# A change to a kernel

A Trainium2 kernel in Tile. Each change is traced through the code before it is run; then its result is given, and at the end why.

## The inputs

From the reference program:

~~~python
D_MODEL = 1024
BATCH = 1
SEQ = 512
DEPTH = 1
PLE_DIM = 256
HEAD_DIM = 64
BRANCH_WIDTH = D_MODEL // 2
N_BRANCHES = 3
NSA_HEADS = BRANCH_WIDTH // HEAD_DIM
NSA_KV_GROUPS = 2
NSA_HPG = NSA_HEADS // NSA_KV_GROUPS
NSA_KV_WIDTH = NSA_KV_GROUPS * HEAD_DIM
NSA_GATE_WIDTH = 3 * NSA_HEADS
CMP_BLOCK = 32
CMP_STRIDE = 16
CMP_HIDDEN = 2 * HEAD_DIM
SEL_BLOCK = 64
SEL_TOPK = 16
WINDOW = 512
Q_BLOCK = 128
SG_GROUPS = 8
SG_CHUNK = 128
RWKV_HEADS = BRANCH_WIDTH // HEAD_DIM
DECAY_LORA = 64
AAA_LORA = 64
RK_SHIFT_WIDTH = 3 * BRANCH_WIDTH + DECAY_LORA + AAA_LORA
IN_SIZES = (BRANCH_WIDTH, 6 * NSA_KV_WIDTH, NSA_GATE_WIDTH, BRANCH_WIDTH,
            BRANCH_WIDTH, BRANCH_WIDTH, BRANCH_WIDTH,
            RK_SHIFT_WIDTH, BRANCH_WIDTH, N_BRANCHES * D_MODEL)
N_IN = 7 * BRANCH_WIDTH + 6 * NSA_KV_WIDTH + NSA_GATE_WIDTH + RK_SHIFT_WIDTH + N_BRANCHES * D_MODEL
NORM_EPS = 1e-6
LN_EPS = 1e-5
GN_EPS = 64e-5
MASK_NEG = -1e30
FORCE_BONUS = 1e4
~~~

The reference program's inputs, by name, type and shape:

~~~text
x: float32 [1, 512, 1024]
p: float32 [1, 1, 512, 256]
norm_g: float32 [1, 1024]
w_in: float32 [1, 1024, 9112]
cmp_w1: float32 [1, 2, 32, 64, 128]
cmp_w2: float32 [1, 2, 128, 64]
cmp_pe: float32 [1, 2, 32, 64]
sg_ln_g: float32 [1, 512]
sg_ln_b: float32 [1, 512]
sg_w: float32 [1, 8, 128, 128]
sg_b: float32 [1, 8, 128]
rk_mu: float32 [1, 1664]
rk_w0: float32 [1, 512]
rk_w2: float32 [1, 64, 512]
rk_a0: float32 [1, 512]
rk_a2: float32 [1, 64, 512]
rk_kk: float32 [1, 8, 64]
rk_ka: float32 [1, 8, 64]
rk_rk: float32 [1, 8, 64]
rk_lnx_g: float32 [1, 512]
rk_lnx_b: float32 [1, 512]
w_branch: float32 [1, 3, 512, 1024]
w_o: float32 [1, 1024, 1024]
ple_norm_g: float32 [1, 1024]
w_ple_gate: float32 [1, 1024, 1024]
w_ple_proj: float32 [1, 256, 1024]
final_norm_g: float32 [1024]
~~~

## The kernel

This version passes the check below. Parts that the changes do not touch are left out, as marked.

~~~python
import math
from contextlib import ExitStack
import concourse.bass as bass
import concourse.tile as tile
from concourse import mybir
from concourse.masks import make_identity
from concourse._compat import with_exitstack
F32 = mybir.dt.float32
R = mybir.dt.float32r
BF = mybir.dt.bfloat16
AF = mybir.ActivationFunctionType
OP = mybir.AluOpType
AX = mybir.AxisListType
PSUM = bass.MemoryType.PSUM
NEG = -1e30
WE, NR, NH, NL = 560, 4, 5, 5
NG = 6
XL = "GV"
XB = 4
XP = 3
KL = "V"
KCA = 3
BS = 3
BO = 1
BP = 2
PS = "VVSG"
ATT = (3, 2, 1, 0)
HOLD = (-1,) * 12 + (3, 4, 5, 6)
CH = {("nz", 3): 7, ("nz", 2): 5}
LV = (("su", 0), ("su", 1), ("sv", 0), ("sv", 1))
C0 = math.exp(-0.5)
O_NQ, O_NKC, O_NVC, O_NKS, O_NVS, O_NKW, O_NVW = 0, 512, 640, 768, 896, 1024, 1152
O_NZ, O_SU, O_SV, O_SZ, O_RS, O_RZ, O_MG = 1304, 1816, 2328, 2840, 3352, 5016, 5528
def f(ap):
    return ap.bitcast(F32)
@with_exitstack
def hybrid_kernel(ctx, tc, x, p, norm_g, w_in, cmp_w1, cmp_w2, cmp_pe, sg_ln_g, sg_ln_b, sg_w, sg_b,
# ... lines 38 to 40 left out
    V, S, G, PE, SY = nc.vector, nc.scalar, nc.gpsimd, nc.tensor, nc.sync
# ... lines 42 to 44 left out
    const = ctx.enter_context(tc.tile_pool(name="const", bufs=1))
    wp = ctx.enter_context(tc.tile_pool(name="wp", bufs=2))
    kp_ctx = ExitStack()
    keep = kp_ctx.enter_context(tc.tile_pool(name="keep", bufs=1))
    pmm = ctx.enter_context(tc.tile_pool(name="pmm", bufs=2, space=PSUM))
    def mm(o, a, b, start, stop, **kw):
        return PE.matmul(o, a, b, start=start, stop=stop, **kw).ins
    ph_ = {"l": V}
    def wload(segs, nk):
        n = sum(s[2] for s in segs)
        m = nk * n
        raw = wp.tile([128, WE], F32, tag="wr", name="wr", bufs=NR)
        h = wp.tile([128, WE], R, tag="wh", name="wh", bufs=NH)
        l = wp.tile([128, WE], R, tag="wl", name="wl", bufs=NL)
# ... lines 59 to 66 left out
    def wparts(segs, nk):
        per = WE // sum(s[2] for s in segs)
        hs, ls = [], []
        for k0 in range(0, nk, per):
            kn = min(per, nk - k0)
            h, l = wload([(w, c0, cn, k0) for w, c0, cn in segs], kn)
            for k in range(kn):
                hs.append(h[:, k, :])
                ls.append(l[:, k, :])
        return hs, ls
    ident = const.tile([128, 128], F32, name="ident")
    make_identity(nc, ident)
    identb = const.tile([128, 128], BF, name="identb")
    V.tensor_copy(identb, ident)
    trib = const.tile([128, 128], BF, name="trib")
# ... lines 82 to 84 left out
    cmask = const.tile([128, 4, 32], BF, name="cmask")
# ... lines 86 to 88 left out
    rowm = const.tile([128, 1], F32, name="rowm")
# ... lines 90 to 92 left out
    gmask = const.tile([128, 2, 64], BF, name="gmask")
# ... lines 94 to 98 left out
    smask = const.tile([128, 8, 64], BF, name="smask")
    G.memset(smask, 1.0)
    G.memset(smask[:, :, 0:1], 0.0)
    tri = const.tile([128, 128], BF, name="tri")
# ... lines 103 to 105 left out
    mhalf = const.tile([128, 32], F32, name="mhalf")
    G.memset(mhalf, -0.5)
    bones = const.tile([128, 128], BF, name="bones")
# ... lines 109 to 111 left out
    hind = const.tile([128, 4, 8], F32, name="hind")
# ... lines 113 to 116 left out
    ng8 = const.tile([8, 128], F32, name="ng8")
    ngp = const.tile([128, 8], F32, name="ngp")
    par = const.tile([128, 128], F32, name="par")
    pcol = {}
    def pc(nm, i=0, n=1):
        return par[:, pcol[nm] + i:pcol[nm] + i + n]
    hp_ctx = ExitStack()
    hp = hp_ctx.enter_context(tc.tile_pool(name="hp", bufs=1, side="right"))
    hH = hp.tile([128, 8, 512], R, name="hH")
    hL = hp.tile([128, 8, 512], R, name="hL")
    def fm_block(c0, n, evac, w=None, srcH=None, srcL=None, nk=8, pool=None):
        hs, ls = wparts([(w_in if w is None else w, c0, n)], nk)
        sH, sL = (hH, hL) if srcH is None else (srcH, srcL)
        ps = pmm.tile([128, 512], F32, tag="mm", name="mm_ps")
        for k in range(nk):
            mm(ps[:n], hs[k], sH[:, k, :], k == 0, False)
            mm(ps[:n], hs[k], sL[:, k, :], False, False)
            mm(ps[:n], ls[k], sH[:, k, :], False, k == nk - 1)
        evac(ps)
    def tm_chunk(segs, srcH, srcL, nk, evac):
        n = sum(s[2] for s in segs)
        hs, ls = wparts(segs, nk)
        for t in range(4):
            ts = slice(t * 128, (t + 1) * 128)
            ps = pmm.tile([128, 512], F32, tag="mm", name="mm_ps")
            for k in range(nk):
                mm(ps[:, :n], srcH[:, k, ts], hs[k], k == 0, False)
                mm(ps[:, :n], srcH[:, k, ts], ls[k], False, False)
                mm(ps[:, :n], srcL[:, k, ts], hs[k], False, k == nk - 1)
            evac(t, ps)
    hcp = []
    xp_ctx = ExitStack()
    xp = xp_ctx.enter_context(tc.tile_pool(name="xp", bufs=1))
    xps = xp_ctx.enter_context(tc.tile_pool(name="xps", bufs=XP, space=PSUM))
    xs_ = xp.tile([128, 4, 1024], F32, name="xs_")
    ssx = xp.tile([128, 4], F32, name="ssx")
    rsx = xp.tile([128, 4], F32, name="rsx")
# ... lines 154 to 157 left out
    pw = pw_ctx.enter_context(tc.tile_pool(name="pw", bufs=1, side="right"))
    prow = pw.tile([128, 128], F32, name="prow")
    G.memset(prow, 0.0)
    row = 0
# ... lines 162 to 180 left out
    ng_ps = xps.tile([128, 8], F32, tag="par", name="ng_ps", bufs=1)
    PE.transpose(ng_ps, ng8, ident[0:8, 0:8])
    V.tensor_copy(ngp, ng_ps)
    for t in range(4):
        ts = slice(t * 128, (t + 1) * 128)
        sqj = xp.tile([128, 1024], F32, tag="sqj", name="sqj", bufs=2)
        S.activation(sqj, xs_[:, t, :], AF.Square, accum_out=ssx[:, t:t + 1])
        V.tensor_scalar(rsx[:, t:t + 1], ssx[:, t:t + 1], 1.0 / 1024, 1e-6, op0=OP.mult, op1=OP.add)
        G.tensor_tensor(rsx[:, t:t + 1], rsx[:, t:t + 1], mhalf[:, 0:1], OP.pow)
        V.tensor_scalar(xs_[:, t, :], xs_[:, t, :], rsx[:, t:t + 1], None, op0=OP.mult)
        for a in range(2):
            ks = slice(4 * a, 4 * a + 4)
            ps = xps.tile([128, 4, 128], F32, tag="xt", name="xt_ps")
            for k in range(4):
                PE.transpose(ps[:, k, :], xs_[:, t, (4 * a + k) * 128:(4 * a + k + 1) * 128], ident)
            tg = xp.tile([128, 4, 128], F32, tag="tg", name="tg", bufs=XB)
            V.tensor_tensor(tg, ps, ngp[:, 4 * a:4 * a + 4].unsqueeze(2).to_broadcast([128, 4, 128]), OP.mult)
            hcp.append(S.copy(hH[:, ks, ts], tg).ins)
            (V if XL[a] == "V" else G).tensor_tensor(hL[:, ks, ts], tg, f(hH[:, ks, ts]), OP.subtract)
    xp_ctx.close()
    AR = keep.tile([128, 2, 4, 512], F32, name="AR")
    kt_, rt = AR[:, 0], AR[:, 1]
    vt = keep.tile([128, 4, 512], F32, name="vt")
    ph_["l"] = V if KL == "V" else G
    st_ctx = ExitStack()
    stp = st_ctx.enter_context(tc.tile_pool(name="stp", bufs=2))
    kcst = const.tile([128, 2, 2, 32], R, name="kcst")
    vcst = const.tile([128, 2, 128], R, name="vcst")
    hm = const.tile([128, 4], F32, name="hm")
# ... lines 210 to 213 left out
    cpp = cp_ctx.enter_context(tc.tile_pool(name="cpp", bufs=1))
    cps = cp_ctx.enter_context(tc.tile_pool(name="cps", bufs=1, space=PSUM))
    kc2 = cpp.tile([128, 2, 2, 512], F32, name="kc2")
# ... lines 217 to 219 left out
    for half in range(2):
        c0 = half * 256
        for kv in range(2):
            hs, ls = wkc[kv]
            ps = pmm.tile([128, 512], F32, tag="mm", name="mm_ps")
            for k in range(8):
                mm(ps[:, :256], hs[k], hH[:, k, c0:c0 + 256], k == 0, False)
                mm(ps[:, :256], hs[k], hL[:, k, c0:c0 + 256], False, False)
                mm(ps[:, :256], ls[k], hH[:, k, c0:c0 + 256], False, k == 7)
            sh = 16 if half else 0
            with tc.issue_after(hcp[-1]):
# ... lines 231 to 235 left out
    pp_ps = cps.tile([128, 128], F32, tag="par", name="par_ps")
    PE.transpose(pp_ps, prow, ident)
    V.tensor_copy(par, pp_ps)
    pw_ctx.close()
    hw = const.tile([128, 3, 4], F32, name="hw")
    V.tensor_scalar(hw[:, 0, :], pc("w0", 0, 4), 0.5, None, op0=OP.mult)
    V.tensor_scalar(hw[:, 1, :], pc("a0", 0, 4), 0.5, None, op0=OP.mult)
    V.tensor_scalar(hw[:, 2, :], pc("ka", 0, 4), 0.5, None, op0=OP.mult)
    omu = const.tile([128, 13], F32, name="omu")
    V.tensor_scalar(omu, pc("mu", 0, 13), -1.0, 1.0, op0=OP.mult, op1=OP.add)
    kam = const.tile([128, 4], F32, name="kam")
    V.tensor_scalar(kam, hw[:, 2, :], -1.0, 1.0, op0=OP.mult, op1=OP.add)
    ph_["l"] = G
    w2t = cpp.tile([128, 2, 128], F32, name="w2t")
# ... lines 250 to 253 left out
    for kv in range(2):
        w1t = cpp.tile([128, 16, 128], F32, tag="w1t", name="w1t", bufs=2)
        for lh in range(2):
            SY.dma_start(w1t[lh * 64:lh * 64 + 64], cmp_w1[0, kv, lh * 16:lh * 16 + 16].rearrange("l d h -> d l h"))
        blk = cpp.tile([128, 16, 64], F32, tag="blk", name="blk", bufs=2)
        src = kc2[:, kv].rearrange("p g (n l) -> p l (g n)", l=16)
        V.tensor_tensor(blk, src, pc("pe", kv * 16, 16).unsqueeze(2).to_broadcast([128, 16, 64]), OP.add)
        w1.append(w1t)
        bl.append(blk)
    hid = cps.tile([128, 128], F32, tag="hid", name="hid")
    for l in range(16):
        for kv in range(2):
            mm(hid[kv * 64:kv * 64 + 64], bl[kv][:, l, :], w1[kv][:, l, :], l == 0, l == 15, skip_group_check=True)
    th = cpp.tile([128, 128], F32, tag="th", name="th")
    S.activation(th, hid, AF.Tanh, scale=0.5)
    V.scalar_tensor_tensor(th, th, 1.0, hid, op0=OP.add, op1=OP.mult)
    slp2 = cps.tile([128, 128], F32, tag="slp", name="slp")
    PE.transpose(slp2, th, ident)
    for kv in range(2):
        slp = slp2[:, kv * 64:kv * 64 + 64]
        sl = cpp.tile([128, 2, 4, 32], F32, tag=f"sl{kv}", name="sl")
        if kv == 0:
            sl = sl[:, 0, 0:2, :].rearrange("p g n -> p (g n)")
            V.tensor_copy(sl, slp)
            pk = cps.tile([128, 64], F32, tag="pk", name="pk")
            mm(pk, w2t[:, 0, :], sl, True, True)
            pk2 = pk.rearrange("p (g n) -> p g n", g=2)
            S.activation(kcst[:, :, 0, :], pk2, AF.Copy, scale=0.5)
            V.scalar_tensor_tensor(kcst[:, :, 1, :], pk2, 0.5, f(kcst[:, :, 0, :]), op0=OP.mult, op1=OP.subtract)
        else:
            V.tensor_copy(sl, slp.rearrange("p (g n) -> p g n", g=2).unsqueeze(2).to_broadcast([128, 2, 4, 32]))
            for g in range(2):
                pk = cps.tile([128, 64], F32, tag="pk", name="pk")
                mm(pk, sl[:, g].rearrange("p a n -> p (a n)"), w2t[:, 1, 0:64], True, True)
                S.activation(vcst[:, g, 0:64], pk, AF.Copy, scale=0.5)
                V.scalar_tensor_tensor(vcst[:, g, 64:128], pk, 0.5, f(vcst[:, g, 0:64]),
                                       op0=OP.mult, op1=OP.subtract)
    sh_ctx = ExitStack()
    shp = sh_ctx.enter_context(tc.tile_pool(name="shp", bufs=1, side="right"))
    wla = shp.tile([128, 512], F32, name="wla")
    Sb = [shp.tile([128, 513], F32, name=f"Sb{i}") for i in range(2)]
# ... lines 295 to 297 left out
    def rs_block(b):
        def ev_s(ps):
            sb = Sb[nsb[0] % 2]
            nsb[0] += 1
            S.activation(sb[:, 1:513], ps, AF.Copy, scale=pc("mu", b))
            o = (rt, kt_, vt)[b // 4][:, b % 4, :] if b < 12 else wla
            V.scalar_tensor_tensor(o, ps, omu[:, b:b + 1], sb[:, 0:512], op0=OP.mult, op1=OP.add)
        fm_block(O_RS + 128 * b, 128, ev_s)
# ... lines 306 to 309 left out
    rp = rk_ctx.enter_context(tc.tile_pool(name="rp", bufs=1))
    Gt = rp.tile([128, 2, 4, 8, 2, 64], F32, name="Gt")
    SV = rp.tile([128, 8, 2, 4, 64], F32, name="SV")
    BKt = rp.tile([128, 8, 4, 2, 64], F32, name="BKt")
    Dt = rp.tile([128, 4, 8], F32, name="Dt")
    G.memset(SV[0:64, 0, 0], 0.0)
    G.memset(SV[64:128, 0, 1], 0.0)
    pr_ctx = ExitStack()
    pr = pr_ctx.enter_context(tc.tile_pool(name="pr", bufs=1))
    rps = pr_ctx.enter_context(tc.tile_pool(name="rps", bufs=1, space=PSUM))
    w2H = pr.tile([128, 2, 512], R, name="w2H")
    w2L = pr.tile([128, 2, 512], R, name="w2L")
    wlS = pr.tile([128, 2, 512], R, name="wlS")
    wtan = S.activation(wla[0:64], wla[0:64], AF.Tanh).ins
    for i, src in ((0, rk_w2), (1, rk_a2)):
        a, o = (slice(0, 64), slice(64, 128)) if i == 0 else (slice(64, 128), slice(0, 64))
        w2r = pr.tile([128, 520], F32, tag="t", name="w2r", bufs=9)
        SY.dma_start(w2r[0:64, 0:512], src[0])
        SY.dma_start(w2r[64:128, 0:512], src[0])
        with tc.issue_after(wtan):
            S.copy(w2H[:, i, :], w2r[:, 0:512])
        V.tensor_tensor(w2L[:, i, :], w2r[:, 0:512], f(w2H[:, i, :]), OP.subtract)
        S.copy(wlS[a, i, :], wla[a])
        V.tensor_tensor(wlS[o, i, :], wla[a], f(wlS[a, i, :]), OP.subtract)
    ss_ps = rps.tile([128, 4, 8], F32, tag="g", name="ss_ps", bufs=2)
    sqs = []
    for q in range(4):
        sq = pr.tile([128, 520], F32, tag="t", name="sq", bufs=9)
        S.activation(sq[:, 0:512], kt_[:, q, :], AF.Square, scale=pc("kk", q))
        sqs.append(sq)
    for t in range(4):
        for q in range(4):
            for u in range(2):
                mm(ss_ps[u * 64:u * 64 + 64, t, :], sqs[q][:, t * 128 + u * 64:t * 128 + u * 64 + 64], hind[:, q, :],
                   q == 0, q == 3, skip_group_check=True)
    rin = pr.tile([128, 4, 8], F32, name="rin")
    V.tensor_scalar(rin, ss_ps, 1e-24, None, op0=OP.max)
    G.tensor_tensor(rin, rin, mhalf.rearrange("p (a b) -> p a b", b=8), OP.pow)
    hi = pr.tile([128, 4, 128], R, name="hi")
    rT = pr.tile([128, 512], R, name="rT")
    V.memset(f(hi), 0.0)
    V.memset(f(rT), 0.0)
    hi_ps = rps.tile([8, 4, 128], F32, tag="g", name="hi_ps", bufs=2)
    for q in range(4):
        PE.transpose(hi_ps[:, q, :], hind[:, q, :], ident)
    S.copy(hi[0:8], hi_ps)
    S.copy(hi[32:40], hi_ps)
    rT_ps = rps.tile([8, 512], F32, tag="g", name="rT_ps", bufs=2)
    for t in range(4):
        PE.transpose(rT_ps[:, t * 128:(t + 1) * 128], rin[:, t, :], ident)
    S.copy(rT[0:8], rT_ps)
    V.tensor_tensor(rT[32:40], rT_ps, f(rT[0:8]), OP.subtract)
    for q in range(4):
        rs_block(q)
        rs_block(8 + q)
        ps = rps.tile([128, 4, 128], F32, tag="y0", name="v_ps")
        for t in range(4):
            PE.transpose(ps[:, t, :], vt[:, q, t * 128:(t + 1) * 128], ident)
        for u in range(2):
            S.copy(SV[64:128, u:8:2, 0, q], ps[u * 64:u * 64 + 64, :, 0:64])
            S.copy(SV[0:64, u:8:2, 1, q], ps[u * 64:u * 64 + 64, :, 64:128])
        def tl(nm, shape=(128, 520)):
            a = pr.tile([128, 520], F32, tag="t", name=nm, bufs=9)
            return a[:, 0:512] if shape[1] == 520 else a.rearrange("p (c t) -> p c t", t=65)
        zw = rps.tile([128, 512], F32, tag="ch", name="zw", bufs=2)
        mm(zw, w2H[:, 0, q * 128:(q + 1) * 128], wlS[:, 0, :], True, False)
        mm(zw, w2L[:, 0, q * 128:(q + 1) * 128], wlS[:, 0, :], False, True)
        sig = tl("sig")
        S.activation(sig, zw, AF.Tanh, scale=0.5, bias=hw[:, 0, q:q + 1])
        V.tensor_scalar(sig, sig, 0.5, 0.5, op0=OP.mult, op1=OP.add)
# ... lines 380 to 386 left out
        S.activation(E2, cum, AF.Exp, scale=C0)
        G.tensor_copy(Dt[:, q, :], E1[:, :, 64])
        za = rps.tile([128, 512], F32, tag="ch", name="za", bufs=2)
        mm(za, w2H[:, 1, q * 128:(q + 1) * 128], wlS[:, 1, :], True, False)
        mm(za, w2L[:, 1, q * 128:(q + 1) * 128], wlS[:, 1, :], False, True)
        ta = tl("ta")
        S.activation(ta, za, AF.Tanh, scale=0.5, bias=hw[:, 1, q:q + 1])
        m1 = tl("m1")
        V.tensor_scalar(m1, ta, hw[:, 2, q:q + 1], kam[:, q:q + 1], op0=OP.mult, op1=OP.add)
        V.tensor_scalar(ta, ta, 0.5, 0.5, op0=OP.mult, op1=OP.add)
        ri = rps.tile([128, 512], F32, tag="ch", name="ri", bufs=2)
        mm(ri, hi[:, q, :], rT, True, True)
        kkn = tl("kkn")
        V.scalar_tensor_tensor(kkn, kt_[:, q, :], pc("kk", q), ri, op0=OP.mult, op1=OP.mult)
        V.tensor_tensor(m1, kt_[:, q, :], m1, OP.mult)
        v3 = lambda a: a.rearrange("p (c t) -> p c t", t=64)
        V.scalar_tensor_tensor(v3(kt_[:, q, :]), v3(kkn), -1.0, E1[:, :, 0:64], op0=OP.mult, op1=OP.mult)
        V.tensor_tensor(kkn, kkn, ta, OP.mult)
        bk = pr.tile([128, 8, 3, 64], F32, tag="bk", name="bk")
        V.tensor_tensor(bk[:, :, 1, :], v3(m1), v3(E2), OP.mult)
        V.tensor_tensor(bk[:, :, 0, :], v3(kkn), v3(E2), OP.mult)
        S.copy(bk[64:128, :, 2, :], bk[64:128, :, 0, :])
        G.tensor_tensor(m1, rt[:, q, :], m1, OP.mult)
        V.tensor_tensor(v3(rt[:, q, :]), v3(rt[:, q, :]), E1[:, :, 1:65], OP.mult)
        bor = pr.tile([128, 128], F32, tag="bor", name="bor")
        V.tensor_scalar(bor, bones, pc("rk", q), None, op0=OP.mult)
        bo = rps.tile([128, 512], F32, tag="g", name="bo", bufs=2)
        mm(bo, bor, m1, True, True)
        V.tensor_tensor(vt[:, q, :], bo, vt[:, q, :], OP.mult)
        for c0 in (0, 4):
            gps = [rps.tile([128, 4, 2, 64], F32, tag="g", name="g_ps", bufs=2) for e in range(2)]
            for c in range(c0, c0 + 4):
                cs = slice(c * 64, c * 64 + 64)
                for e in range(2):
                    r0 = e * 64
                    st = bk[r0:r0 + 64, c, e:e + 2, :].rearrange("p s t -> p (s t)")
                    mm(gps[e][:, c - c0], st, AR[r0:r0 + 64, :, q, cs], True, True)
            for e in range(2):
                V.tensor_tensor(Gt[:, e, q, c0:c0 + 4], gps[e],
                                gmask.unsqueeze(1).to_broadcast([128, 4, 2, 64]), OP.mult)
        for c0 in (0, 4):
            ps = rps.tile([128, 4, 128], F32, tag="y1", name="bk_ps")
            for c in range(c0, c0 + 4):
                PE.transpose(ps[:, c - c0, :], bk[:, c, 0:2].rearrange("p s t -> p (s t)"), ident)
            S.copy(BKt[:, c0:c0 + 4, q, 0, :], ps[:, :, 0:64])
            S.copy(BKt[0:64, c0:c0 + 4, q, 1, :], ps[64:128, :, 64:128])
# ... lines 433 to 436 left out
    iv = ch_ctx.enter_context(tc.tile_pool(name="iv", bufs=1))
    rps = ch_ctx.enter_context(tc.tile_pool(name="rps2", bufs=1, space=PSUM))
    XT = iv.tile([128, 32, 64], F32, name="XT")
    G.memset(XT, 0.0)
    iv_ctx = ExitStack()
    iv1 = iv_ctx.enter_context(tc.tile_pool(name="iv1", bufs=1))
    Ml = iv1.tile([128, 32, 32], F32, name="Ml")
    Xl = iv1.tile([128, 32, 32], F32, name="Xl")
    tmp = iv1.tile([128, 1024], F32, name="itmp")
    Dg = tmp.rearrange("p (q c t) -> p q c t", q=4, c=8)
    for Q, cp in enumerate((S.copy, G.tensor_copy, V.tensor_copy, S.copy)):
        rs = slice(32 * Q, 32 * Q + 32)
        cp(Dg[rs], Gt[rs, Q // 2, :, :, 0, 32 * (Q % 2):32 * (Q % 2) + 32])
    X11 = tmp.rearrange("p (a b) -> p a b", b=32)
    Xd, Tt = Ml, Xl
# ... lines 452 to 454 left out
    for s in range(31):
        n, j = 31 - s, s + 1
        tv = tmp[:, :n * j].rearrange("p (a b) -> p a b", b=j)
        V.tensor_tensor(tv, Ml[:, s + 1:32, s:s + 1].to_broadcast([128, n, j]),
                        Xl[:, s:s + 1, 0:j].to_broadcast([128, n, j]), OP.mult)
        V.tensor_tensor(Xl[:, s + 1:32, 0:j], Xl[:, s + 1:32, 0:j], tv, OP.add)
    V.transpose(X11.rearrange("p a t -> p t a"), Xl.rearrange("p t s -> p s t"))
# ... lines 462 to 465 left out
    iv_ps = [rps.tile([128, 16, 32], F32, tag=f"y{a}", name="iv_ps") for a in range(2)]
    hlf = [(slice(e * 64, e * 64 + 32), slice(e * 64 + 32, e * 64 + 64)) for e in range(2)]
    for w in range(2):
        for m in range(16 * w, 16 * w + 16):
            for e, (a, o) in enumerate(hlf):
                mm(iv_ps[w][o, m % 16, :], Gt[a, e, m // 8, m % 8, 0, 32:64], X11[a, m, :], True, True)
        for e, (a, o) in enumerate(hlf):
            (S.copy if e else V.tensor_copy)(Tt[o, 16 * w:16 * w + 16, :], iv_ps[w][o])
    for w in range(2):
        for m in range(16 * w, 16 * w + 16):
            for e, (a, o) in enumerate(hlf):
                mm(iv_ps[w][a, m % 16, :], Tt[o, m, :], XT[o, m, 32:64], True, True)
        for e, (a, o) in enumerate(hlf):
            (S.copy if e else V.tensor_copy)(XT[a, 16 * w:16 * w + 16, 32:64], iv_ps[w][a])
    for c0, c1 in ((0, 1), (1, 3), (3, 8)):
        for e in range(2):
            rs = slice(e * 64, e * 64 + 64)
            S.copy(Gt[rs, e, :, c0:c1, 0, :], kt_[rs, :, c0 * 64:c1 * 64].rearrange("p q (c t) -> p q c t", t=64))
    iv_ctx.close()
    canch = []
    own = [slice(0, 64), slice(64, 128)]
    for c in range(8):
        cs = slice(c * 64, c * 64 + 64)
        u = c % 2
        if u == 0:
            Yp = [rps.tile([128, 4, 64], F32, tag=f"y{a}", name="Yp") for a in range(2)]
        r_ps = rps.tile([128, 4, 64], F32, tag="ch", name="r_ps", bufs=2)
        for q in range(4):
            for e in range(2):
                mm(r_ps[own[e], q, :], Gt[:, e, q, c, 0, :], SV[:, c, e, q, :], True, True)
        for q in range(4):
            for e in range(2):
                mm(Yp[u][own[e], q, :], rt[own[e], q, cs], SV[own[e], c, e, q, :], q == 0, False,
                   skip_group_check=True)
        r_sb = iv.tile([128, 4, 64], F32, tag="r_sb", name="r_sb", bufs=2)
        S.copy(r_sb, r_ps)
        u_ps = rps.tile([128, 4, 64], F32, tag="ch", name="u_ps", bufs=2)
        for q in range(4):
            for e in range(2):
                mm(u_ps[own[e], q, :], XT[own[e], q * 8 + c, :], r_sb[own[e], q, :], True, True)
        V.tensor_copy(SV[own[0], c, 0], u_ps[own[0]])
        S.copy(SV[own[1], c, 1], u_ps[own[1]])
        if c < 7:
            s_ps = rps.tile([128, 4, 64], F32, tag="ch", name="st_ps", bufs=2)
            for q in range(4):
                for e in range(2):
                    mm(s_ps[own[e], q, :], BKt[:, c, q, e, :], SV[:, c, e, q, :], True, True)
            tn = iv.tile([128, 4, 64], F32, tag="tn", name="tn", bufs=2)
            dbc = Dt[:, :, c:c + 1].to_broadcast([128, 4, 64])
            if c == 0:
                V.tensor_tensor(tn, s_ps, dbc, OP.mult)
            else:
                V.tensor_tensor(tn, s_ps, sn, OP.add)
                V.tensor_tensor(tn, tn, dbc, OP.mult)
            sn = tn
            V.tensor_copy(SV[own[0], c + 1, 0], tn[own[0]])
            S.copy(SV[own[1], c + 1, 1], tn[own[1]])
        for q in range(4):
            for e in range(2):
                last = mm(Yp[u][own[e], q, :], Gt[:, e, q, c, 1, :], SV[:, c, e, q, :], False, q == 3,
                          skip_group_check=True)
        canch.append(last)
        if u == 1:
            t = c // 2
            ts = slice(t * 128, (t + 1) * 128)
            mu = iv.tile([128, 2, 4], F32, tag="mu", name="mu", bufs=2)
            yc = iv.tile([128, 2, 4, 64], F32, tag="yc", name="yc", bufs=2)
            for a in range(2):
                V.tensor_reduce(mu[:, a, :], Yp[a], axis=AX.X, op=OP.add)
            V.tensor_scalar(mu, mu, 1.0 / 64, None, op0=OP.mult)
            for a in range(2):
                V.tensor_tensor(yc[:, a], Yp[a], mu[:, a, :].unsqueeze(2).to_broadcast([128, 4, 64]),
                                OP.subtract)
            ysq = iv.tile([128, 2, 4, 64], F32, tag="ysq", name="ysq", bufs=1)
            S.activation(ysq, yc, AF.Square)
            va = iv.tile([128, 2, 4], F32, tag="va", name="va", bufs=2)
            V.tensor_reduce(va, ysq, axis=AX.X, op=OP.add)
            V.tensor_scalar(va, va, 1.0 / 64, 64e-5, op0=OP.mult, op1=OP.add)
            G.tensor_tensor(va, va, mhalf[:, 0:8].rearrange("p (a b) -> p a b", b=4), OP.pow)
            V.tensor_tensor(yc, yc, va.unsqueeze(3).to_broadcast([128, 2, 4, 64]), OP.mult)
            ps = rps.tile([128, 4, 128], F32, tag="g", name="yt_ps")
            for q in range(4):
                for a in range(2):
                    for e in range(2):
                        mm(ps[own[e], q, a * 64:a * 64 + 64], yc[own[e], a, q, :], ident[own[e], own[e]], True, True)
            for q in range(4):
                V.scalar_tensor_tensor(vt[:, q, ts], ps[:, q, :], pc("lnx_g", q), vt[:, q, ts],
                                       op0=OP.mult, op1=OP.add)
    for nm, off in (("su", O_SU), ("sv", O_SV)):
        for hf in range(2):
            ph_["l"] = V if (nm, hf) in LV else G
            def ev_t(t, ps, nm=nm, hf=hf):
                st = stp.tile([128, 512], F32, tag="st", name="st")
                if nm == "sz":
                    S.activation(st[:, 0:256], ps[:, 0:256], AF.Tanh, scale=0.5)
                    V.scalar_tensor_tensor(st[:, 0:256], st[:, 0:256], 1.0, ps[:, 0:256], op0=OP.add, op1=OP.mult)
                else:
                    S.copy(st[:, 0:256], ps[:, 0:256])
                SY.dma_start(dr[nm][t * 128:(t + 1) * 128, hf * 256:hf * 256 + 256], st[:, 0:256])
            tm_chunk([(w_in, off + 256 * hf, 256)], hH, hL, 8, ev_t)
    for m in range(NG):
        ph_["l"] = V if m < 3 else G
        def ev_m(ps, m=m):
            st = stp.tile([128, 512], F32, tag="st", name="st")
            S.activation(st, ps, AF.Tanh, scale=0.5)
            SY.dma_start(dr["sg"][m * 128:(m + 1) * 128, :], st)
# ... lines 572 to 575 left out
    for nm, off in (("sz", O_SZ),):
        for hf in range(2):
            def ev_t(t, ps, nm=nm, hf=hf):
                st = stp.tile([128, 512], F32, tag="st", name="st")
                if nm == "sz":
                    S.activation(st[:, 0:256], ps[:, 0:256], AF.Tanh, scale=0.5)
                    V.scalar_tensor_tensor(st[:, 0:256], st[:, 0:256], 1.0, ps[:, 0:256], op0=OP.add, op1=OP.mult)
                else:
                    S.copy(st[:, 0:256], ps[:, 0:256])
                SY.dma_start(dr[nm][t * 128:(t + 1) * 128, hf * 256:hf * 256 + 256], st[:, 0:256])
            tm_chunk([(w_in, off + 256 * hf, 256)], hH, hL, 8, ev_t)
    sg_ctx = ExitStack()
    sp = sg_ctx.enter_context(tc.tile_pool(name="sp", bufs=2))
    z0 = sp.tile([128, 512], F32, tag="z", name="z0", bufs=1)
    lng = sp.tile([128, 512], F32, tag="lng", name="lng", bufs=1)
    lnb = sp.tile([128, 512], F32, tag="lnb", name="lnb", bufs=1)
    SY.dma_start(lng, sg_ln_g.to_broadcast([128, 512]))
    SY.dma_start(lnb, sg_ln_b.to_broadcast([128, 512]))
    us = sp.tile([128, 4, 512], F32, tag="us", name="us", bufs=1)
    wsT = sp.tile([128, 8, 128], F32, tag="wsT", name="wsT", bufs=1)
    for a in range(2):
        wsr = us[:, a].rearrange("p (g t) -> p g t", g=4)
        SY.dma_start(wsr, sg_w[0, 4 * a:4 * a + 4].rearrange("g t s -> t g s"))
        ps = rps.tile([128, 4, 128], F32, tag="s", name="ws_ps")
        for g in range(4):
            PE.transpose(ps[:, g, :], wsr[:, g, :], ident)
        V.tensor_tensor(wsT[:, 4 * a:4 * a + 4, :], ps, tri.unsqueeze(1).to_broadcast([128, 4, 128]), OP.mult)
    vn = sp.tile([128, 4, 512], F32, tag="vn", name="vn", bufs=1)
    mv = sp.tile([128, 4, 2], F32, tag="mv", name="mv", bufs=1)
    for t in range(4):
# ... lines 606 to 608 left out
        bs = sp.tile([128, 6], F32, tag="bs", name="bs", bufs=1)
        V.bn_stats(bs, vn[:, t, :])
        V.bn_aggr(mv[:, t, :], bs)
    rs4 = sp.tile([128, 4], F32, tag="rs4", name="rs4", bufs=1)
    V.tensor_scalar(rs4, mv[:, :, 1], 1e-5, None, op0=OP.add)
    G.tensor_tensor(rs4, rs4, mhalf[:, 0:4], OP.pow)
    for t in range(4):
        V.tensor_scalar(vn[:, t, :], vn[:, t, :], mv[:, t, 0:1], rs4[:, t:t + 1], op0=OP.subtract, op1=OP.mult)
        G.tensor_tensor(vn[:, t, :], vn[:, t, :], lng, OP.mult)
        V.tensor_tensor(vn[:, t, :], vn[:, t, :], lnb, OP.add)
    for g in range(8):
        ps = rps.tile([128, 4, 64], F32, tag="s", name="mx_ps")
        mm(ps, wsT[:, g, :], vn[:, :, g * 64:g * 64 + 64], True, True)
        V.scalar_tensor_tensor(us[:, :, g * 64:g * 64 + 64], ps, pc("sg_b", g), us[:, :, g * 64:g * 64 + 64],
                               op0=OP.add, op1=OP.mult)
    for t in range(4):
# ... lines 625 to 628 left out
    for q in range(4):
        ps = rps.tile([128, 512], F32, tag="s", name="ut_ps")
        for t in range(4):
            PE.transpose(ps[:, t * 128:(t + 1) * 128], us[:, t, q * 128:(q + 1) * 128], ident)
        S.copy(vn[:, q, :], ps)
        SY.dma_start(dr["y1"][q * 128:(q + 1) * 128, :], vn[:, q, :])
    for nm, off in (("rz", O_RZ), ("nz", O_NZ)):
        for q in range(4):
            def ev_z(ps, nm=nm, q=q):
                st = stp.tile([128, 512], F32, tag="st", name="st")
                S.activation(st, ps, AF.Tanh, scale=0.5)
                V.scalar_tensor_tensor(st, st, 1.0, ps, op0=OP.add, op1=OP.mult)
                SY.dma_start(dr[nm][q * 128:(q + 1) * 128, :], st)
# ... lines 642 to 650 left out
    yp = yp_ctx.enter_context(tc.tile_pool(name="yp", bufs=2, side="right"))
    nsaY = yp.tile([128, 4, 512], F32, name="nsaY", bufs=1)
    def ytiles():
        return (yp.tile([128, 4, 512], R, tag="ysH", name="ysH"), yp.tile([128, 4, 512], R, tag="ysL", name="ysL"))
    def split(h, l, src, sc):
        S.activation(h, src, AF.Copy, scale=sc)
        V.scalar_tensor_tensor(l, src, sc, f(h), op0=OP.mult, op1=OP.subtract)
    zp_ctx = ExitStack()
    zp = zp_ctx.enter_context(tc.tile_pool(name="zp", bufs=4))
    y1H, y1L = ytiles()
    for q in range(4):
        zs = zp.tile([128, 512], F32, tag="z", name="zs")
# ... lines 663 to 665 left out
    for q in range(4):
        zs = zp.tile([128, 512], F32, tag="z", name="zs")
        SY.dma_start(zs, dr["rz"][q * 128:(q + 1) * 128, :])
        V.scalar_tensor_tensor(vt[:, q, :], vt[:, q, :], pc("lnx_b", q), zs, op0=OP.add, op1=OP.mult)
        split(y2H[:, q, :], y2L[:, q, :], vt[:, q, :], 0.5)
    zp_ctx.close()
    kp_ctx.close()
    nsa_ctx = ExitStack()
    nsa = nsa_ctx.enter_context(tc.tile_pool(name="nsa", bufs=1, side="right"))
    qst = nsa.tile([128, 4, 2, 512], R, name="qst")
    kst = [nsa.tile([128, 2, 2, 512], R, name=f"kst{b}") for b in range(2)]
    vst = nsa.tile([128, 4, 2, 2, 128], R, name="vst")
    gate = nsa.tile([128, 4, 24], F32, name="gate")
    def ev_v(t, ps):
        pv = ps[:, 0:256].rearrange("p (b g d) -> p b g d", b=2, g=2)
        S.copy(vst[:, t, :, :, 0:64], pv)
        V.tensor_tensor(vst[:, t, :, :, 64:128], pv, f(vst[:, t, :, :, 0:64]), OP.subtract)
        S.activation(gate[:, t, :], ps[:, 256:280], AF.Tanh, scale=0.5)
        V.tensor_scalar(gate[:, t, :], gate[:, t, :], 0.5, 0.5, op0=OP.mult, op1=OP.add)
    tm_chunk([(w_in, O_NVS, 128), (w_in, O_NVW, 152)], hH, hL, 8, ev_v)
    for q in range(4):
        def ev_q(ps, q=q):
            S.activation(qst[0:64, q, 0, :], ps[0:64], AF.Copy, scale=0.125)
            S.activation(qst[64:128, q, 1, :], ps[64:128], AF.Copy, scale=0.125)
            V.scalar_tensor_tensor(qst[64:128, q, 0, :], ps[0:64], 0.125, f(qst[0:64, q, 0, :]),
                                   op0=OP.mult, op1=OP.subtract)
            V.scalar_tensor_tensor(qst[0:64, q, 1, :], ps[64:128], 0.125, f(qst[64:128, q, 1, :]),
                                   op0=OP.mult, op1=OP.subtract)
        fm_block(O_NQ + 128 * q, 128, ev_q)
    for b in range(2):
        def ev_k(ps, b=b):
            K = kst[b]
            for g in range(2):
                a, o = (slice(0, 64), slice(64, 128)) if g == 0 else (slice(64, 128), slice(0, 64))
                S.copy(K[a, g, 0, :], ps[a])
                S.copy(K[o, g, 0, :], ps[a])
                V.tensor_tensor(K[a, g, 1, :], ps[a], f(K[a, g, 0, :]), OP.subtract)
                V.tensor_tensor(K[o, g, 1, :], ps[a], f(K[a, g, 0, :]), OP.subtract)
        fm_block((O_NKS, O_NKW)[b], 128, ev_k)
    gp = ctx.enter_context(tc.tile_pool(name="gp", bufs=2))
    macc = gp.tile([128, 8, 512], F32, name="macc", bufs=1)
    def merge(b, yH, yL, first, fin, after=()):
        for m in range(8):
          with ExitStack() as es:
            if m < len(after) and after[m] is not None:
                es.enter_context(tc.issue_after(after[m]))
            sg = gp.tile([128, 512], F32, tag="sg", name="sg")
            if b == 1 and m < NG:
                SY.dma_start(sg, dr["sg"][m * 128:(m + 1) * 128, :])
            else:
                fm_block(O_MG + b * 1024 + m * 128, 128, lambda ps: S.activation(sg, ps, AF.Tanh, scale=0.5))
            def ev_b(ps):
                if first:
                    V.scalar_tensor_tensor(macc[:, m, :], sg, 1.0, ps, op0=OP.add, op1=OP.mult)
                else:
                    V.scalar_tensor_tensor(sg, sg, 1.0, ps, op0=OP.add, op1=OP.mult)
                    G.tensor_tensor(macc[:, m, :], macc[:, m, :], sg, OP.add)
                fin(m)
            fm_block(m * 128, 128, ev_b, w_branch[b], yH, yL, 4)
    at_ctx = ExitStack()
    ap_ = at_ctx.enter_context(tc.tile_pool(name="att", bufs=2, side="right"))
    aps = at_ctx.enter_context(tc.tile_pool(name="aps", bufs=1, space=PSUM))
    anch = []
    for i in ATT:
        isl = slice(i * 128, (i + 1) * 128)
        W = (i + 1) * 128
        sc = aps.tile([128, 8, 64], F32, tag="pt", name="sc_c", bufs=BP)
        for h in range(8):
            mm(sc[:, h, :], qst[:, h // 2, h % 2, isl], kcst[:, h // 4].rearrange("p a n -> p (a n)"), True, True)
        pcm = ap_.tile([128, 8, 32], F32, tag="pcm", name="pcm")
        mx8 = ap_.tile([128, 8], F32, tag="mx8", name="mx8")
        sm8 = ap_.tile([128, 8], F32, tag="sm8", name="sm8")
        V.tensor_tensor(pcm, sc[:, :, 0:32], cmask[:, i:i + 1, :].to_broadcast([128, 8, 32]), OP.add)
        V.tensor_tensor(pcm, sc[:, :, 32:64], pcm, OP.add)
        V.tensor_reduce(mx8, pcm, axis=AX.X, op=OP.max)
        V.tensor_tensor(pcm, pcm, mx8.unsqueeze(2).to_broadcast([128, 8, 32]), OP.subtract)
        S.activation(pcm, pcm, AF.Exp)
        V.tensor_reduce(sm8, pcm, axis=AX.X, op=OP.add)
        V.reciprocal(sm8, sm8)
        gv = gate[:, i, :].rearrange("p (h b) -> p b h", b=3)
        if i == 0:
            V.scalar_tensor_tensor(sm8, sm8, rowm, gv[:, 0, :], op0=OP.mult, op1=OP.mult)
        else:
            V.tensor_tensor(sm8, sm8, gv[:, 0, :], OP.mult)
        V.tensor_tensor(pcm, pcm, sm8.unsqueeze(2).to_broadcast([128, 8, 32]), OP.mult)
        for g in range(2):
            o_ps = aps.tile([128, 512], F32, tag="o", name="o_ps", bufs=BO)
            pc_ps = aps.tile([128, 128], F32, tag="pt", name="pc_ps", bufs=BP)
            PE.transpose(pc_ps, pcm[:, 4 * g:4 * g + 4, :].rearrange("p h n -> p (h n)"), ident)
            pd = ap_.tile([128, 4, 128], F32, tag="pd", name="pd", bufs=1)
            ph = ap_.tile([128, 512], R, tag="ph", name="ph", bufs=3)
            pl = ap_.tile([128, 512], R, tag="pl", name="pl", bufs=3)
            V.tensor_tensor(pd, pc_ps.unsqueeze(1).to_broadcast([128, 4, 128]),
                            hm.unsqueeze(2).to_broadcast([128, 4, 128]), OP.mult)
            pd2 = pd.rearrange("p h t -> p (h t)")
            S.copy(ph, pd2)
            V.tensor_tensor(pl, pd2, f(ph), OP.subtract)
            mm(o_ps, vcst[:, g, :], ph, True, False)
            mm(o_ps[0:64], vcst[:, g, 0:64], pl, False, False)
            for b in range(2):
                P = ap_.tile([128, 4, 512], F32, tag="P", name="P")
                mx = ap_.tile([128, 4], F32, tag="mx", name="mx")
                sm = ap_.tile([128, 4], F32, tag="sm", name="sm")
                for hh in range(4):
                    h = g * 4 + hh
                    s_ps = aps.tile([128, 512], F32, tag="s", name="s_ps", bufs=BS)
                    qs = qst[:, h // 2, h % 2, isl]
                    mm(s_ps[:, :W], qs, kst[b][:, g, 0, :W], True, False)
                    mm(s_ps[:, :W], qs, kst[b][:, g, 1, :W], False, False)
                    mm(s_ps[:, i * 128:W], identb, trib, False, True)
                    V.tensor_reduce(mx[:, hh:hh + 1], s_ps[:, :W], axis=AX.X, op=OP.max, negate=True)
                    S.activation(P[:, hh, :W], s_ps[:, :W], AF.Exp, bias=mx[:, hh:hh + 1],
                                 accum_out=sm[:, hh:hh + 1])
# ... lines 779 to 786 left out
                for kt in range(i + 1):
                    p_ps = aps.tile([128, 512], F32, tag="pt", name="p_ps", bufs=BP)
                    for hh in range(4):
                        PE.transpose(p_ps[:, hh * 128:hh * 128 + 128], P[:, hh, kt * 128:kt * 128 + 128], ident)
                    ph = ap_.tile([128, 512], R, tag="ph", name="ph", bufs=3)
                    pl = ap_.tile([128, 512], R, tag="pl", name="pl", bufs=3)
                    S.copy(ph, p_ps)
                    V.tensor_tensor(pl, p_ps, f(ph), OP.subtract)
                    mm(o_ps[0:64], vst[:, kt, b, g, 0:64], pl, False, False)
                    last = mm(o_ps, vst[:, kt, b, g, :], ph, False, b == 1 and kt == i)
            anch.append(last)
            ot = ap_.tile([64, 512], F32, tag="ot", name="ot", bufs=1)
            S.copy(ot, o_ps[64:128])
# ... lines 800 to 806 left out
    hold = [None if h < 0 else anch[h] for h in HOLD]
    merge(1, y1H, y1L, True, lambda m: None, hold[:8])
    merge(2, y2H, y2L, False, lambda m: None, hold[8:])
    y0H, y0L = ytiles()
    for q in range(4):
        zs = gp.tile([128, 512], F32, tag="sg", name="zs")
# ... lines 813 to 815 left out
    mp = ctx.enter_context(tc.tile_pool(name="mp", bufs=1))
    mH = mp.tile([128, 8, 512], R, name="mH")
    mL = mp.tile([128, 8, 512], R, name="mL")
    ep = ctx.enter_context(tc.tile_pool(name="ep", bufs=1))
    x1 = ep.tile([128, 4, 1024], F32, name="x1")
    pp = ep.tile([128, 4, 1024], F32, name="pp")
    fg = ep.tile([128, 1024], F32, name="fg")
    for t in range(4):
        S.dma_start(x1[:, t, :], x[t * 128:(t + 1) * 128, :])
    S.dma_start(fg, final_norm_g.unsqueeze(0).to_broadcast([128, 1024]))
    def fin(m):
        split(mH[:, m, :], mL[:, m, :], macc[:, m, :], 0.5)
    merge(0, y0H, y0L, False, fin)
    yp_ctx.close()
    hp_ctx.close()
    eps = ctx.enter_context(tc.tile_pool(name="eps", bufs=2, space=PSUM))
    e2 = ctx.enter_context(tc.tile_pool(name="e2", bufs=1, side="right"))
    for cc in range(4):
        def ev_o(t, ps, cc=cc):
            V.tensor_tensor(x1[:, t, cc * 256:cc * 256 + 256], ps[:, 0:256], x1[:, t, cc * 256:cc * 256 + 256],
                            OP.add)
        tm_chunk([(w_o, cc * 256, 256)], mH, mL, 8, ev_o)
    hT2 = e2.tile([128, 8, 512], R, name="hT2")
    lT2 = e2.tile([128, 8, 512], R, name="lT2")
    s1 = e2.tile([128, 4], F32, name="s1")
    s2 = e2.tile([128, 4, 4], F32, name="s2")
    s3 = e2.tile([128, 4], F32, name="s3")
    for t in range(4):
        ts = slice(t * 128, (t + 1) * 128)
        sqj = e2.tile([128, 1024], F32, tag="sqj", name="sqj")
        S.activation(sqj, x1[:, t, :], AF.Square, accum_out=s1[:, t:t + 1])
        V.tensor_scalar(s1[:, t:t + 1], s1[:, t:t + 1], 1.0 / 1024, 1e-6, op0=OP.mult, op1=OP.add)
        G.tensor_tensor(s1[:, t:t + 1], s1[:, t:t + 1], mhalf[:, 0:1], OP.pow)
        G.tensor_scalar(s1[:, t:t + 1], s1[:, t:t + 1], 0.5, None, op0=OP.mult)
        for a in range(2):
            ps = eps.tile([128, 4, 128], F32, tag="tp", name="x1_ps")
            for k in range(4):
                PE.transpose(ps[:, k, :], x1[:, t, (4 * a + k) * 128:(4 * a + k + 1) * 128], ident)
            tg = e2.tile([128, 4, 128], F32, tag="tg", name="tg", bufs=2)
            V.tensor_tensor(tg, ps, pc("ple_g", 4 * a, 4).unsqueeze(2).to_broadcast([128, 4, 128]), OP.mult)
            S.copy(hT2[:, 4 * a:4 * a + 4, ts], tg)
            V.tensor_tensor(lT2[:, 4 * a:4 * a + 4, ts], tg, f(hT2[:, 4 * a:4 * a + 4, ts]), OP.subtract)
    pt = e2.tile([128, 4, 256], F32, name="pt")
    SY.dma_start(pt, p.rearrange("(t q) d -> q t d", q=128))
    pH = e2.tile([128, 2, 512], R, name="pH")
    pL = e2.tile([128, 2, 512], R, name="pL")
    for k in range(2):
        ps = eps.tile([128, 512], F32, tag="pt", name="pt_ps")
        for t in range(4):
            PE.transpose(ps[:, t * 128:(t + 1) * 128], pt[:, t, k * 128:(k + 1) * 128], ident)
        S.copy(pH[:, k, :], ps)
        V.tensor_tensor(pL[:, k, :], ps, f(pH[:, k, :]), OP.subtract)
    for cc in range(2):
        tm_chunk([(w_pp, cc * 512, 512)], pH, pL, 2,
                 lambda t, ps, cc=cc: S.activation(pp[:, t, cc * 512:cc * 512 + 512], ps, AF.Copy, scale=0.5))
    for cc in range(4):
        cs = slice(cc * 256, cc * 256 + 256)
        def ev_g(t, ps, cc=cc, cs=cs):
            gt = e2.tile([128, 256], F32, tag="gt", name="gt", bufs=2)
            S.activation(gt, ps[:, 0:256], AF.Tanh, scale=s1[:, t:t + 1])
            V.scalar_tensor_tensor(gt, gt, 1.0, pp[:, t, cs], op0=OP.add, op1=OP.mult)
            V.tensor_tensor(x1[:, t, cs], x1[:, t, cs], gt, OP.add)
            sq = e2.tile([128, 256], F32, tag="sq", name="sq", bufs=2)
# ... lines 879 to 895 left out
_INS = ['x', 'p', 'norm_g', 'w_in', 'cmp_w1', 'cmp_w2', 'cmp_pe', 'sg_ln_g', 'sg_ln_b', 'sg_w', 'sg_b',
        'rk_mu', 'rk_w0', 'rk_w2', 'rk_a0', 'rk_a2', 'rk_kk', 'rk_ka', 'rk_rk', 'rk_lnx_g', 'rk_lnx_b',
        'w_branch', 'w_o', 'ple_norm_g', 'w_ple_gate', 'w_ple_proj', 'final_norm_g']
_OUT_SHAPE = (1, 512, 1024)
def kernel(**inputs):
# ... lines 901 to 905 left out
    for name in _INS:
        a = np.ascontiguousarray(inputs[name])
        arrays[f"in_{name}_dram"] = a
        args.append(nc.dram_tensor(f"in_{name}_dram", a.shape, mybir.dt.from_np(a.dtype),
                                   kind="ExternalInput").ap())
    args.append(nc.dram_tensor("out_0_dram", _OUT_SHAPE, F32, kind="ExternalOutput").ap())
# ... lines 912 to 916 left out
~~~

## The check

Each version is built for the chip and then run in the instruction-level simulator with its race detector on. The run must end, and the outputs must be finite and agree with the reference within bounds. A version can fail by a data race, a semaphore race, a deadlock, NaN or inf, wrong values, a read of memory that it has not written, or a refusal by the build. The simulator fills memory that was never written with NaN and refuses most reads of bytes that still belong to an earlier tile. Tile gives a tile its slot at its first write; tiles of one tag take their slots in the order in which the code first writes them, while other ready work may be reordered; a deadlock over slots is found when the kernel is built. The race detector takes semaphore waits and drains, with what follows from them, as order. Queue order serves between TensorE's matmuls and transposes, except in the row-tile case below; on another engine it does not order a compute instruction's write after an earlier compute instruction's read, whatever the distance. It also counts as data races, when nothing orders them, two engines on one PSUM bank and 32-partition quadrant, reads included; two matmuls from different row tiles of one tiling mode into one bank and quadrant; and two Pool instructions in which different Q7 cores both read or both write the same 16 partitions, the cores being counted from each operand's start partition. A wait on an engine's compute instruction covers its earlier compute instructions. Most reads of SBUF or PSUM bytes last written under another tensor's name are refused, padding included.

## Change 1, to the kernel above

~~~diff
--- before.py
+++ after.py
@@ -488,15 +488,15 @@
         cs = slice(c * 64, c * 64 + 64)
         u = c % 2
         if u == 0:
-            Yp = [rps.tile([128, 4, 64], F32, tag=f"y{a}", name="Yp") for a in range(2)]
+            Yp = [rps.tile([128, 2, 2, 64], F32, tag=f"y{a}", name="Yp") for a in range(2)]
         r_ps = rps.tile([128, 4, 64], F32, tag="ch", name="r_ps", bufs=2)
         for q in range(4):
             for e in range(2):
                 mm(r_ps[own[e], q, :], Gt[:, e, q, c, 0, :], SV[:, c, e, q, :], True, True)
-        for q in range(4):
-            for e in range(2):
-                mm(Yp[u][own[e], q, :], rt[own[e], q, cs], SV[own[e], c, e, q, :], q == 0, False,
-                   skip_group_check=True)
+        for e in range(2):
+            for q in range(4):
+                mm(Yp[u][own[q % 2], q // 2, e, :], rt[own[e], q, cs], SV[own[e], c, e, q, :], q < 2 and e == 0,
+                   False, skip_group_check=True)
         r_sb = iv.tile([128, 4, 64], F32, tag="r_sb", name="r_sb", bufs=2)
         S.copy(r_sb, r_ps)
         u_ps = rps.tile([128, 4, 64], F32, tag="ch", name="u_ps", bufs=2)
@@ -520,21 +520,22 @@
             sn = tn
             V.tensor_copy(SV[own[0], c + 1, 0], tn[own[0]])
             S.copy(SV[own[1], c + 1, 1], tn[own[1]])
-        for q in range(4):
-            for e in range(2):
-                last = mm(Yp[u][own[e], q, :], Gt[:, e, q, c, 1, :], SV[:, c, e, q, :], False, q == 3,
-                          skip_group_check=True)
+        for e in range(2):
+            for q in range(4):
+                last = mm(Yp[u][own[q % 2], q // 2, e, :], Gt[:, e, q, c, 1, :], SV[:, c, e, q, :], False,
+                          q >= 2 and e == 1, skip_group_check=True)
         canch.append(last)
         if u == 1:
             t = c // 2
             ts = slice(t * 128, (t + 1) * 128)
             mu = iv.tile([128, 2, 4], F32, tag="mu", name="mu", bufs=2)
             yc = iv.tile([128, 2, 4, 64], F32, tag="yc", name="yc", bufs=2)
+            Yv = [y.rearrange("p a e i -> p (a e) i") for y in Yp]
             for a in range(2):
-                V.tensor_reduce(mu[:, a, :], Yp[a], axis=AX.X, op=OP.add)
+                V.tensor_reduce(mu[:, a, :], Yv[a], axis=AX.X, op=OP.add)
             V.tensor_scalar(mu, mu, 1.0 / 64, None, op0=OP.mult)
             for a in range(2):
-                V.tensor_tensor(yc[:, a], Yp[a], mu[:, a, :].unsqueeze(2).to_broadcast([128, 4, 64]),
+                V.tensor_tensor(yc[:, a], Yv[a], mu[:, a, :].unsqueeze(2).to_broadcast([128, 4, 64]),
                                 OP.subtract)
             ysq = iv.tile([128, 2, 4, 64], F32, tag="ysq", name="ysq", bufs=1)
             S.activation(ysq, yc, AF.Square)
@@ -543,14 +544,14 @@
             V.tensor_scalar(va, va, 1.0 / 64, 64e-5, op0=OP.mult, op1=OP.add)
             G.tensor_tensor(va, va, mhalf[:, 0:8].rearrange("p (a b) -> p a b", b=4), OP.pow)
             V.tensor_tensor(yc, yc, va.unsqueeze(3).to_broadcast([128, 2, 4, 64]), OP.mult)
-            ps = rps.tile([128, 4, 128], F32, tag="g", name="yt_ps")
+            ps = rps.tile([128, 2, 2, 2, 64], F32, tag="g", name="yt_ps")
+            for a in range(2):
+                for k in range(2):
+                    PE.transpose(ps[:, a, k].rearrange("p h t -> p (h t)"),
+                                 yc[:, a, 2 * k:2 * k + 2].rearrange("p e i -> p (e i)"), ident)
             for q in range(4):
-                for a in range(2):
-                    for e in range(2):
-                        mm(ps[own[e], q, a * 64:a * 64 + 64], yc[own[e], a, q, :], ident[own[e], own[e]], True, True)
-            for q in range(4):
-                V.scalar_tensor_tensor(vt[:, q, ts], ps[:, q, :], pc("lnx_g", q), vt[:, q, ts],
-                                       op0=OP.mult, op1=OP.add)
+                vq = vt[:, q, ts].rearrange("p (a t) -> p a t", a=2)
+                V.scalar_tensor_tensor(vq, ps[:, :, q // 2, q % 2, :], pc("lnx_g", q), vq, op0=OP.mult, op1=OP.add)
     for nm, off in (("su", O_SU), ("sv", O_SV)):
         for hf in range(2):
             ph_["l"] = V if (nm, hf) in LV else G
~~~

### Trace

1. Hunks in order.
- Hunk 1a: `Yp` (PSUM pool `rps2`, tags `y0`, `y1`) changes shape from [128,4,64] to [128,2,2,64] fp32, still 1024 bytes per partition.
- Hunk 1b: the first Yp matmul loop swaps to e outer, q inner. The output becomes `Yp[u][own[q % 2], q // 2, e, :]` and start becomes `q < 2 and e == 0`. Operands `rt[own[e], q, cs]` and `SV[own[e], c, e, q, :]` are unchanged.
- Hunk 2a: the second Yp loop gets the same order and output; stop becomes `q >= 2 and e == 1`.
- Hunk 2b: a view `Yv` of [128,4,64] feeds `tensor_reduce` and the subtraction into `yc`.
- Hunk 3: `yt_ps` (tag `g`) becomes [128,2,2,2,64]. Sixteen identity matmuls become four `PE.transpose`; the `vt` update reads `ps[:, :, q // 2, q % 2, :]`.

2. PSUM space. `Yp`: 2·2·64·4 = 1024 bytes, padded to one bank. `yt_ps`: 2·2·2·64·4 = 2048 bytes, one bank, equal to 4·128·4 before. No tag grows and no SBUF tile is added.

3. The first Yp loop by hand, c = 0, u = 0, all outputs in the one bank of tag `y0`. Columns are fp32, (q//2)·128 + e·64. Each matmul has K = 64, M = 64. The Trainium skill, "TensorE: Matmul & The Clock Gate", states that the row position comes from the start partition of lhsT and rhs, and the column position from the start partition of the output.
- e=0,q=0: row 0, out partitions 0–63, columns 0–63, start.
- e=0,q=1: row 0, out 64–127, columns 0–63, start.
- e=0,q=2: row 0, out 0–63, columns 128–191.
- e=0,q=3: row 0, out 64–127, columns 128–191.
- e=1,q=0: row 64, out 0–63, columns 64–127.
- e=1,q=1: row 64, out 64–127, columns 64–127.
- e=1,q=2: row 64, out 0–63, columns 192–255.
- e=1,q=3: row 64, out 64–127, columns 192–255.

4. Written-bits. The two starting matmuls clear the bank's bits on quadrants 0–1 and 2–3. The six others use columns not yet written in their quadrants, so they overwrite. No later matmul into this tile starts a group. The second loop (K = 128, `Gt[:, e, q, c, 1, :]`) writes each of the eight regions once more and finds the bits set, so it adds. For c = 1 the same holds in `y1`; for c = 2 and c = 7 fresh tiles or the second tile repeat the pattern. All 256 columns on all 128 partitions are written before `Yv` is read, so the accumulation itself is sound.

5. Do two row tiles write one bank and quadrant? In the passing code the output was `Yp[u][own[e], q, :]` with operands on `own[e]`: row tile 0 wrote only quadrants 0–1 and row tile 64 only quadrants 2–3. After the change the output half follows `q % 2` while the operand half follows `e`. From step 3, quadrants 0–1 of the bank are written by (e=0, q=0 and 2) from row 0 and by (e=1, q=0 and 2) from row 64; quadrants 2–3 likewise by q=1 and 3. All eight matmuls are 64×64, one tiling mode. The Trainium skill, "PSUM — Partial Sum Buffer", states that two TensorE writes from different row tiles of one tiling mode into one bank and quadrant collide, that disjoint columns of a bank give no separation, and that software has to synchronise them. The check counts this pair as a data race unless a wait or drain orders it.

6. Does anything order e=0 against e=1? The eight matmuls are written back to back. Tile gives two TensorE instructions into one tensor queue order only, and the check does not accept queue order across row tiles. With no drain between them here, an order would need a wait, for example on another engine's instruction that itself followed the e=0 matmuls, standing in front of the e=1 matmuls. The inputs of e=1 at c = 0 are `rt[64:128, q, 0:64]`, written in the q loop far earlier, and `SV[64:128, 0, 1]`, written by `G.memset(SV[64:128, 0, 1], 0.0)`. Both are also read or long finished before the `r_ps` matmuls, so neither depends on the e=0 Yp matmuls. The swap of loop order puts one matmul between (e=0,q=2) and (e=1,q=0), and one between (e=0,q=3) and (e=1,q=1), which is distance and not a wait.

7. Could reordering insert a wait? The scheduler may place the `u_ps` matmuls, which wait on `S.copy(r_sb, r_ps)`, among the Yp matmuls. That copy waits on the `r_ps` matmuls, and that wait covers TensorE instructions queued earlier than those. Order would follow only where all four e=0 Yp matmuls are queued before the last `r_ps` matmul and all four e=1 matmuls after a `u_ps` matmul. The code writes `r_ps` first, and at c = 0 all inputs of both groups are ready together. For c ≥ 1, `SV[own[e], c, e]` is needed by `r_ps` and Yp alike, from `V.tensor_copy(SV[own[0], c + 1, 0], ...)` and `S.copy(SV[own[1], c + 1, 1], ...)`; the scalar copy waits on `tn`, which precedes every Yp matmul of trip c. That arrangement would be needed on all eight trips, and no printed line asks for it. The pair (e=0,q=2), (e=1,q=0) at c = 0 stays unordered.

8. Second loop. Operands span all 128 partitions, so every matmul has row position 0 and K = 128: one row tile. It also waits on the copies from `u_ps` into `SV[own[e], c, e]`. No conflict is added here.

9. Statistics. `Yv[a]` merges adjacent dims (k, e) into index 2k+e; partition h·64+t holds token t of chunk a for q = 2k+h, head half e. The reduction over 64 channels is per head and token, as before. Each VectorE instruction has one PSUM tensor input; shapes [128,4] and [128,4,64] agree.

10. Transposes. Input `yc[:, a, 2k:2k+2]` is contiguous [128,128], partitions (h,t), columns (e,i), fully written by the subtraction and scale. Output `ps[:, a, k]` is columns a·256+k·128 onward, 128 wide, partitions (e,i), columns (h,t), fp32 to fp32 with the full `ident`. All four use the whole array, one row tile, and each overwrites its own columns. For q = 3, `ps[:, :, 1, 1, :]` gives partitions (e,i) by (a,t), matching `vt[:, 3, ts]` split as a·64+t. Both views are [128,2,64], with `pc("lnx_g", q)` a per-partition scalar. The layout yields the right values.

11. Removed block. The sixteen identity matmuls carried waits on `yc` and on the `g` slot; the transposes touch the same tiles and take the same dependencies. `canch.append(last)` still records the last matmul of each trip.

12. Weighing. Space, written-bits, layout and operand legality close. The fault left is that of steps 5 to 7: row tiles 0 and 64 write the same quadrants of bank `y0` with only queue order between them, met at c = 0, before any changed reader runs. Whether the builder refuses this pattern the Trainium skill does not say; operands and tile positions are legal singly. The forecast is a data race on the `Yp` PSUM bank.

Verdict before the run: it fails with a data race (chance of passing: 7 in 100).

### Result

The version failed with a data race.

~~~text
PsumBankConflict: PSUM bank conflict (core 0): PE WRITE(Yp_1709) and the earlier PE WRITE(Yp_1709) both use PSUM bank 2, partitions 0-31, and nothing orders them: the earlier instruction is PE instruction #1210 and engine PE is only synchronized with PE instructions through #1162. PSUM collision: two Tensor Engine matmuls from different row tiles (stationary operands at SBUF partitions 0 and 64, tiling mode 64x64) write the same PSUM bank quadrant (partitions 0-63 and 0-63) without ordering. The PE array runs different row tiles of one tiling mode concurrently; on trn2 this is NRT error 1004 (PSUM_COLLISION) at 4 or more fp32 columns per matmul and silently wrong sums at 1-2 columns.
Prior Instruction I-1722 :  PE Matmult out=[dt.float32@Yp_1709_set+128:[[256, 64], [1, 64]]] in=[dt.float32@SV_713_set+128:[[4096, 64], [1, 64]], dt.float32@AR_248_set+3072:[[4096, 64], [1, 64]]] start_tensor_calc=False stop_tensor_calc=False tile_size=(64, 64) tile_position=(0, 0) 
Current Instruction I-1724 :  PE Matmult out=[dt.float32@Yp_1709_set+64:[[256, 64], [1, 64]]] in=[dt.float32@SV_713_set+262400:[[4096, 64], [1, 64]], dt.float32@AR_248_set+264192:[[4096, 64], [1, 64]]] start_tensor_calc=False stop_tensor_calc=False tile_size=(64, 64) tile_position=(64, 0) 
~~~

## Trying a fix

Step 5 found it, and step 6 the missing wait: PE I-1722 (e=0, q=2, row tile 0) and I-1724 (e=1, q=0, row tile 64) both write `Yp_1709`, bank 2, partitions 0–63, mode 64x64. Indexing the two `Yp` tiles by `e`, not `u`, gives each row tile its own bank.

~~~diff
--- before.py
+++ after.py
@@ -496,5 +496,5 @@
         for e in range(2):
             for q in range(4):
-                mm(Yp[u][own[q % 2], q // 2, e, :], rt[own[e], q, cs], SV[own[e], c, e, q, :], q < 2 and e == 0,
+                mm(Yp[e][own[q % 2], u, q // 2, :], rt[own[e], q, cs], SV[own[e], c, e, q, :], u == 0 and q < 2,
                    False, skip_group_check=True)
         r_sb = iv.tile([128, 4, 64], F32, tag="r_sb", name="r_sb", bufs=2)
@@ -523,6 +523,6 @@
         for e in range(2):
             for q in range(4):
-                last = mm(Yp[u][own[q % 2], q // 2, e, :], Gt[:, e, q, c, 1, :], SV[:, c, e, q, :], False,
-                          q >= 2 and e == 1, skip_group_check=True)
+                last = mm(Yp[e][own[q % 2], u, q // 2, :], Gt[:, e, q, c, 1, :], SV[:, c, e, q, :], False,
+                          u == 1 and q >= 2, skip_group_check=True)
         canch.append(last)
         if u == 1:
@@ -531,11 +531,10 @@
             mu = iv.tile([128, 2, 4], F32, tag="mu", name="mu", bufs=2)
             yc = iv.tile([128, 2, 4, 64], F32, tag="yc", name="yc", bufs=2)
-            Yv = [y.rearrange("p a e i -> p (a e) i") for y in Yp]
-            for a in range(2):
-                V.tensor_reduce(mu[:, a, :], Yv[a], axis=AX.X, op=OP.add)
+            for e in range(2):
+                V.tensor_reduce(mu[:, :, e:4:2], Yp[e], axis=AX.X, op=OP.add)
             V.tensor_scalar(mu, mu, 1.0 / 64, None, op0=OP.mult)
-            for a in range(2):
-                V.tensor_tensor(yc[:, a], Yv[a], mu[:, a, :].unsqueeze(2).to_broadcast([128, 4, 64]),
-                                OP.subtract)
+            for e in range(2):
+                V.tensor_tensor(yc[:, :, e:4:2, :], Yp[e],
+                                mu[:, :, e:4:2].unsqueeze(3).to_broadcast([128, 2, 2, 64]), OP.subtract)
             ysq = iv.tile([128, 2, 4, 64], F32, tag="ysq", name="ysq", bufs=1)
             S.activation(ysq, yc, AF.Square)
~~~

Each bank now receives 64x64 matmuls from one row tile only, with no more PSUM. The starts at `u == 0`, `q < 2` clear both halves; chunk `u == 1` finds clear bits and overwrites, then the second loop adds. Stepped slices restore head order 2k+e in `mu` and `yc`. The main risk is the K=128 loop of one chunk meeting the next chunk's 64-row matmuls in one bank, but those are different tiling modes. Passing is likely. Chance of passing: 84 in 100.

The patched version passed the check.

The patched version passed the check; it was not run on a chip. The patch cures the fault: each row tile of the first loop writes its own bank, without a wait between the two. The pass does not test the new start flags, the stepped readers or the transposes separately. It gives up a possible overlap: each `Yp` tile now holds both chunks, so its reduction must wait for the odd trip's matmuls. No other printed place needs mending.

## Why change 1 failed

Matmuls from different row tiles of one tiling mode into one bank and quadrant collide unless synchronized; so state the message and the Trainium skill, "PSUM — Partial Sum Buffer". Before the change `Yp[u][own[e], q, :]` kept each row tile in its own quadrants. A run on a chip could go wrong too: these matmuls write 64 columns, within the skill's measured collision case (not run on a chip).

The trace in hindsight. Step 5 decided it, and steps 6 and 7 named the reported pair. Step 3's output columns match the message.

Two claims in step 7 are false. The first is "Order would follow only where all four e=0 Yp matmuls are queued before the last `r_ps` matmul". Another TensorE instruction placed between the groups, waiting on an evacuation that followed later PE work, would also give order. The second is that for `r_ps` and Yp "at c = 0 all inputs of both groups are ready together": `r_ps` also reads `Gt[:, e, q, c, 0, :]`, which `S.copy(Gt[rs, e, :, c0:c1, 0, :], ...)` writes only after the inverse has read it, while `rt` and `SV` were written before. The reported pair does not depend on this. Step 7 otherwise rested on a guess about the scheduler; the message shows that no wait covering the earlier matmul fell between the pair.

The result settles step 12's doubt: the build accepted the pattern. The patched version replaced step 9's `Yv`, but kept step 10's transposes and `vt` update, and these passed with it. The trace named no second fault, and the run of the patched version showed none.

To carry over. When a change alters the PSUM output index, the operand partitions or the order of matmuls with K below 128, list for each matmul the operands' start partition and the output's bank and quadrants. Two row tiles of one tiling mode that share a bank and quadrant need a cure, such as different banks or quadrants, one row tile for both, or a wait or drain between them; separate columns and queue order do not protect them.
